# Keeping all seven weight terms, the plain blocks included, in the `tsum` scratch for the later projection passes

A Trainium2 kernel in raw Bass, reviewed for correctness before it was run.

## The reference

~~~python
import jax, jax.numpy as jnp
from jax import lax
import numpy as np
D_MODEL = 1024
BATCH = 1
SEQ = 2048
DEPTH = 2
DEC_BATCH = 8
DEC_SEQ = 16
PAST_LEN = 128
CHUNK = 64
N_PAST_CHUNKS = 8
PAST_BAND = N_PAST_CHUNKS * CHUNK
BAND = (N_PAST_CHUNKS + 1) * CHUNK
MIX_WIDTH = 3 * D_MODEL // 4
X_WIDTH = D_MODEL // 4
D_INNER = MIX_WIDTH + X_WIDTH
HD_A = 64
H_A = MIX_WIDTH // HD_A
REL_CLIP = 128
DK_B = 128
DV_B = 128
H_B = MIX_WIDTH // DK_B
H_X = 4
HD_X = X_WIDTH // H_X
N_MEM = 256
N_MIXERS = 2
N_A = (DEPTH + 1) // 2
N_B = DEPTH // 2
D_PROJ = 3 * MIX_WIDTH + X_WIDTH + D_INNER
EPS = 1e-6
NEG = -1e30
F32 = jnp.float32
kernel_name = 'hybrid_streaming_encoder_step'
def rmsnorm(x, g):
    x32 = x.astype(F32)
    y = x32 * lax.rsqrt(jnp.mean(x32 * x32, axis=-1, keepdims=True) + EPS)
    return (y * g.astype(F32)).astype(x.dtype)
def heads(t, h, d):
    return t.reshape(*t.shape[:-1], h, d)
def rel_bias_lookup(table, dist):
    idx = jnp.clip(dist, -REL_CLIP, REL_CLIP) + REL_CLIP
    return table[:, idx].astype(F32)
def band_attn_prompt(q, k, v, table):
    b, t = q.shape[:2]
    nc = t // CHUNK
    qc = q.reshape(b, nc, CHUNK, H_A, HD_A)
    pad = ((0, 0), (N_PAST_CHUNKS, 0), (0, 0), (0, 0), (0, 0))
    kp = jnp.pad(k.reshape(b, nc, CHUNK, H_A, HD_A), pad)
    vp = jnp.pad(v.reshape(b, nc, CHUNK, H_A, HD_A), pad)
    kb = jnp.concatenate([kp[:, j:j + nc] for j in range(N_PAST_CHUNKS + 1)], axis=2)
    vb = jnp.concatenate([vp[:, j:j + nc] for j in range(N_PAST_CHUNKS + 1)], axis=2)
    s = jnp.einsum('bcqhd,bckhd->bchqk', qc, kb).astype(F32) * (HD_A ** -0.5)
    dist = PAST_BAND + jnp.arange(CHUNK)[:, None] - jnp.arange(BAND)[None, :]
    s = s + rel_bias_lookup(table, dist)
    valid = (jnp.arange(BAND) // CHUNK)[None, :] >= (N_PAST_CHUNKS - jnp.arange(nc))[:, None]
    s = jnp.where(valid[None, :, None, None, :], s, NEG)
    p = jax.nn.softmax(s, axis=-1).astype(v.dtype)
    o = jnp.einsum('bchqk,bckhd->bcqhd', p, vb)
    return o.reshape(b, t, MIX_WIDTH)
def band_attn_sample(q, k, v, k_cache, v_cache, table):
    b, s_len = q.shape[:2]
    L = k_cache.shape[1]
    kk = jnp.concatenate([k_cache.astype(k.dtype), k], axis=1)
    vv = jnp.concatenate([v_cache.astype(v.dtype), v], axis=1)
    s = jnp.einsum('bqhd,bkhd->bhqk', q, kk).astype(F32) * (HD_A ** -0.5)
    dist = L + jnp.arange(s_len)[:, None] - jnp.arange(L + s_len)[None, :]
    s = s + rel_bias_lookup(table, dist)
    p = jax.nn.softmax(s, axis=-1).astype(v.dtype)
    o = jnp.einsum('bhqk,bkhd->bqhd', p, vv)
    return o.reshape(b, s_len, MIX_WIDTH)
def hgrn2_inputs(a, b, c, lb):
    q = heads(a, H_B, DK_B).astype(F32)
    z = heads(b, H_B, DK_B).astype(F32)
    i = heads(c, H_B, DV_B).astype(F32)
    lbh = lb.reshape(H_B, DK_B)
    log_f = jnp.logaddexp(jnp.log(lbh), jnp.log1p(-lbh) + jax.nn.log_sigmoid(z))
    k = (1.0 - lbh) * jax.nn.sigmoid(-z)
    return q, k, i, log_f
def hgrn2_block(S, q, k, i, log_f):
    t = q.shape[1]
    A = jnp.cumsum(log_f, axis=1)
    causal = jnp.tril(jnp.ones((t, t), dtype=bool))
    diff = A[:, :, None] - A[:, None, :]
    decay = jnp.exp(jnp.where(causal[None, :, :, None, None], diff, -jnp.inf))
    attn = jnp.einsum('bthk,btshk,bshk->bhts', q, decay, k)
    o = jnp.einsum('bhts,bshv->bthv', attn, i) + jnp.einsum('bthk,bhkv->bthv', q * jnp.exp(A), S)
    a_last = A[:, -1]
    S_new = jnp.exp(a_last)[..., None] * S + jnp.einsum('bshk,bshv->bhkv', k * jnp.exp(a_last[:, None] - A), i)
    return S_new, o
def hgrn2_prompt(q, k, i, log_f):
    b, t = q.shape[:2]
    nb = t // CHUNK
    def to_blocks(u):
        return u.reshape(b, nb, CHUNK, *u.shape[2:]).swapaxes(0, 1)
    S0 = jnp.zeros((b, H_B, DK_B, DV_B), F32)
    S, o = lax.scan(lambda S, xs: hgrn2_block(S, *xs), S0,
                    (to_blocks(q), to_blocks(k), to_blocks(i), to_blocks(log_f)))
    return S, o.swapaxes(0, 1).reshape(b, t, H_B, DV_B)
def hgrn2_out(o, g, dtype):
    o = rmsnorm(o, g.reshape(H_B, DV_B))
    return o.reshape(*o.shape[:-2], MIX_WIDTH).astype(dtype)
def mem_kv(mem, g, w):
    kv = rmsnorm(mem, g) @ w
    return heads(kv[..., :X_WIDTH], H_X, HD_X), heads(kv[..., X_WIDTH:], H_X, HD_X)
def cross_attn(q, mk, mv):
    s = jnp.einsum('bthd,bmhd->bhtm', q, mk.astype(q.dtype)).astype(F32) * (HD_X ** -0.5)
    p = jax.nn.softmax(s, axis=-1).astype(q.dtype)
    o = jnp.einsum('bhtm,bmhd->bthd', p, mv.astype(q.dtype))
    return o.reshape(*o.shape[:-2], X_WIDTH)
def in_proj(x, g, w):
    p = rmsnorm(x, g) @ w
    m = MIX_WIDTH
    return (p[..., :m], p[..., m:2 * m], p[..., 2 * m:3 * m],
            heads(p[..., 3 * m:3 * m + X_WIDTH], H_X, HD_X), p[..., 3 * m + X_WIDTH:])
def out_proj(x, mix_o, xq, mk, mv, gate, w):
    y = jnp.concatenate([mix_o, cross_attn(xq, mk, mv)], axis=-1) * jax.nn.silu(gate)
    return x + y @ w
def setup_inputs(seed: int = 0) -> dict:
    key = jax.random.key(seed)
    ks = jax.random.split(key, 18)
    band_len = min(PAST_BAND, PAST_LEN)
    def nrm(k, shape, s=1.0):
        return s * jax.random.normal(k, shape, F32)
    return {
        'x_prompt': nrm(ks[0], (BATCH, SEQ, D_MODEL)),
        'x_sample': nrm(ks[1], (DEC_BATCH, DEC_SEQ, D_MODEL)),
        'cache_a_k': nrm(ks[2], (N_A, DEC_BATCH, band_len, H_A, HD_A)),
        'cache_a_v': nrm(ks[3], (N_A, DEC_BATCH, band_len, H_A, HD_A)),
        'state_b': nrm(ks[4], (N_B, DEC_BATCH, H_B, DK_B, DV_B), 0.3),
        'cache_mem_k': nrm(ks[5], (DEPTH, DEC_BATCH, N_MEM, H_X, HD_X)),
        'cache_mem_v': nrm(ks[6], (DEPTH, DEC_BATCH, N_MEM, H_X, HD_X)),
        'mem_prompt': nrm(ks[7], (BATCH, N_MEM, D_MODEL)),
        'ln_g': 1.0 + nrm(ks[8], (DEPTH, D_MODEL), 0.02),
        'w_in': nrm(ks[9], (DEPTH, D_MODEL, D_PROJ), D_MODEL ** -0.5),
        'w_out': nrm(ks[10], (DEPTH, D_INNER, D_MODEL), D_INNER ** -0.5),
        'rel_bias_table': nrm(ks[11], (N_A, H_A, 2 * REL_CLIP + 1), 0.5),
        'lower_bounds': nrm(ks[12], (N_B, MIX_WIDTH)),
        'hgrn_norm_g': 1.0 + nrm(ks[13], (N_B, MIX_WIDTH), 0.02),
        'mem_norm_g': 1.0 + nrm(ks[14], (DEPTH, D_MODEL), 0.02),
        'w_mem_kv': nrm(ks[15], (DEPTH, D_MODEL, 2 * X_WIDTH), D_MODEL ** -0.5),
        'final_g': 1.0 + nrm(ks[16], (D_MODEL,), 0.02),
    }
def reference(x_prompt, x_sample, cache_a_k, cache_a_v, state_b, cache_mem_k, cache_mem_v, mem_prompt,
              ln_g, w_in, w_out, rel_bias_table, lower_bounds, hgrn_norm_g, mem_norm_g, w_mem_kv, final_g):
    lb_all = jnp.cumsum(jax.nn.softmax(lower_bounds.astype(F32), axis=0), axis=0)
    lb_all = lb_all - lb_all[:1]
    xp, xs = x_prompt, x_sample
    ak_p, av_p, sb_p, mk_pl, mv_pl, ak_s, av_s, sb_s = [], [], [], [], [], [], [], []
    for l in range(DEPTH):
        j = l // N_MIXERS
        mk_p, mv_p = mem_kv(mem_prompt, mem_norm_g[l], w_mem_kv[l])
        a_p, b_p, c_p, xq_p, g_p = in_proj(xp, ln_g[l], w_in[l])
        a_s, b_s, c_s, xq_s, g_s = in_proj(xs, ln_g[l], w_in[l])
        if l % N_MIXERS == 0:
            k_p, v_p = heads(b_p, H_A, HD_A), heads(c_p, H_A, HD_A)
            o_p = band_attn_prompt(heads(a_p, H_A, HD_A), k_p, v_p, rel_bias_table[j])
            k_s, v_s = heads(b_s, H_A, HD_A), heads(c_s, H_A, HD_A)
            o_s = band_attn_sample(heads(a_s, H_A, HD_A), k_s, v_s, cache_a_k[j], cache_a_v[j], rel_bias_table[j])
            keep = min(PAST_BAND, k_p.shape[1])
            ak_p.append(k_p[:, -keep:])
            av_p.append(v_p[:, -keep:])
            ak_s.append(k_s)
            av_s.append(v_s)
        else:
            S_p, o = hgrn2_prompt(*hgrn2_inputs(a_p, b_p, c_p, lb_all[j]))
            o_p = hgrn2_out(o, hgrn_norm_g[j], xp.dtype)
            S_s, o = hgrn2_block(state_b[j].astype(F32), *hgrn2_inputs(a_s, b_s, c_s, lb_all[j]))
            o_s = hgrn2_out(o, hgrn_norm_g[j], xs.dtype)
            sb_p.append(S_p.astype(xp.dtype))
            sb_s.append(S_s.astype(state_b.dtype))
        xp = out_proj(xp, o_p, xq_p, mk_p, mv_p, g_p, w_out[l])
        xs = out_proj(xs, o_s, xq_s, cache_mem_k[l], cache_mem_v[l], g_s, w_out[l])
        mk_pl.append(mk_p)
        mv_pl.append(mv_p)
    y_prompt = rmsnorm(xp, final_g)
    y_sample = rmsnorm(xs, final_g)
    return (y_prompt, y_sample, jnp.stack(ak_p), jnp.stack(av_p), jnp.stack(sb_p), jnp.stack(mk_pl), jnp.stack(mv_pl),
            jnp.stack(ak_s), jnp.stack(av_s), jnp.stack(sb_s))
_drawn_inputs = setup_inputs
def setup_inputs(seed=0):
    import zlib
    import numpy as np
    out = dict(_drawn_inputs(seed))
    spreads = {}
    factors = {'hgrn_norm_g': 6.024, 'mem_norm_g': 2.773, 'final_g': 2.858}
    for name, (base, spread) in spreads.items():
        noise = np.random.default_rng([zlib.crc32(name.encode()), seed]).standard_normal(out[name].shape)
        drawn = base * np.exp(spread * noise) if base else spread * noise
        out[name] = __import__('jax').numpy.asarray(drawn.astype(out[name].dtype))
    for name, factor in factors.items():
        out[name] = (out[name] * factor).astype(out[name].dtype)
    return out
~~~

## The kernel before

This version passed the check below.

Parts that the change does not touch are left out, as marked.

~~~python
from contextlib import ExitStack
import concourse.bass as bass
from concourse import mybir
F32 = mybir.dt.float32
F32R = mybir.dt.float32r
U32 = mybir.dt.uint32
ALU = mybir.AluOpType
ACT = mybir.ActivationFunctionType
AX_X = mybir.AxisListType.X
P = 128
D = 1024
KD = D // P
SEQ = 2048
NT = SEQ // P
TS = NT
NTOK = SEQ + P
SB, SL = 8, 16
MIX = 768
MG = MIX // P
HA, HD = 12, 64
HX = 4
NMEM = 256
XW = HX * HD
NG = (3 * MIX + XW + D) // P
CHUNK = 64
BAND = 640
CLIP = 128
EPS = 1e-6
DEPTH = 2
BIG = 1e30
GQ, GK, GV, GX, GG = 0, MG, 2 * MG, 3 * MG, 3 * MG + 2
HALF, SHALF = 2 * P, P // 2
PASSES, TERMS, WPAIRS = NT // 4, 7, NG // 2
STEPS = TERMS * WPAIRS
ORDER = [0, 1, 2] + list(range(GG // 2, NG // 2)) + list(range(3, GG // 2))
def place(step):
    p, r = divmod(step, STEPS)
    c, j = divmod(r, TERMS)
    return p, c, j
def scale_of(c, l):
    g = 2 * ORDER[c]
    return -HD ** -0.5 if GX <= g < GG or g < GK and l == 0 else 1.0
BLOCKS = [(0, 512), (512, 512), (1024, 384), (1408, 384), (1792, 384)]
NBLK = len(BLOCKS)
# ... lines 45 to 59 left out
class Semaphores:
# ... lines 61 to 64 left out
    def __call__(self, name):
        self.held.append(self.ctx.enter_context(self.nc.semaphore(name)))
        return self.held[-1]
    def software(self, name):
        return self._software.enter_context(self.nc.semaphore(name))
# ... lines 70 to 82 left out
class Ahead:
    def __init__(self, sem, name):
        self.sem, self.loads = sem(name), []
    def issue(self, sp):
        for out, src in self.loads:
            sp.dma_start(out, src).then_inc(self.sem, 16)
    def wait(self, eng):
        eng.wait_ge(self.sem, 16 * len(self.loads))
class Keep:
# ... lines 92 to 95 left out
    def borrow(self, nc):
        with ExitStack() as shadow:
            self.wkv = [shadow.enter_context(nc.sbuf_tensor(f"bg_wkvb{i}", [P, 2, 2 * XW], F32)) for i in range(2)]
            self.sq = shadow.enter_context(nc.sbuf_tensor("bg_sq", [P, D], mybir.dt.bfloat16))
# ... lines 100 to 105 left out
class Early:
    COUNT, TILES = 5, [TS, 0, 1, 2, 3]
    def __init__(self, nc, sem, sb_far, small, w_in, neg_half):
# ... lines 109 to 111 left out
        self.first.buf = sb_far("pj1_wraw0", [P, KD, 2 * P])
        self.first.loads = [(self.first.buf[:], w_in[1].rearrange("(k p) (c n) -> c p k n", p=P, n=2 * P)[ORDER[0]])]
        self.junk = sb_far("np_junk", [P, D], mybir.dt.bfloat16)
        self.ss, self.ms, self.rs = small
# ... lines 116 to 137 left out
class Sample:
    STEPS = 4
# ... lines 140 to 187 left out
class Halves:
    SLOTS = TERMS + 2
    SUMS = {0: ((0, 0), (1, 1), ALU.add), 2: ((1, 0), (0, 0), ALU.subtract), 4: ((0, 1), (1, 1), ALU.subtract),
            5: ((0, 0), (0, 1), ALU.add), 6: ((1, 0), (1, 1), ALU.add)}
    PLAIN = {1: (0, 0), 3: (1, 1)}
    def __init__(self, nc, sem, l):
        self.nc, self.l = nc, l
        self.sum, self.hi, self.lo = {}, {}, {}
        self.s_raw, self.s_hi, self.s_lo, self.s_add = (sem(f"x{l}_{n}") for n in ("raw", "hi", "lo", "add"))
    def slot(self, i, sb, shadowed):
        n, l = HALF + (SHALF if i < TERMS else 0), self.l
        self.hi[i] = sb(f"x{l}_hi{i}", [P, 4, n], F32R)
        with ExitStack() as shadow:
            self.sum[i] = shadowed(shadow)(f"x{l}_sum{i}", [P, 4, n])
        self.lo[i] = sb(f"x{l}_lo{i}", [P, 4, n], F32R)
    def raws(self, sb, shadowed):
# ... lines 204 to 212 left out
    def of(self, store, p, j):
        return store[(TERMS * p + j) % self.SLOTS][:, :, 0:self.width(p)]
    def source(self, p, j):
        if p == 0:
            return self.raw0[self.PLAIN[j]][:] if j in self.PLAIN else self.of(self.sum, p, j)
        return self.of(self.sum, p, j) if j == 0 else {1: self.raw[0, 0], 2: self.raw[1, 0], 3: self.raw[1, 1],
                                                       4: self.raw[0, 1], 5: self.raw[0, 0], 6: self.spare}[j]
    MADE = {0: {0: 1, 2: 2, 4: 3, 5: 4, 6: 5}, 1: {0: 1, 6: 2, 2: 3, 5: 4, 4: 5}}
    def add(self, nc, dve, p, j):
        a, b, op = self.SUMS[j]
        raw = self.raw if p else self.raw0
        if p:
            dve.wait_ge(self.s_add, 5 * p + self.MADE[1][j] - 1)
            if j == 5:
                dve.wait_ge(self.s_lo, TERMS * p + 2)
        nc.vector.tensor_tensor(self.source(p, j), raw[a][:], raw[b][:], op).then_inc(self.s_add, 1)
    def high(self, nc, act, p, j):
        if j in self.SUMS:
            act.wait_ge(self.s_add, 5 * p + self.MADE[min(p, 1)][j])
        nc.scalar.copy(self.of(self.hi, p, j), self.source(p, j)).then_inc(self.s_hi, 1)
    def low(self, nc, dve, p, j):
        dve.wait_ge(self.s_hi, TERMS * p + j + 1)
        nc.vector.tensor_tensor(self.of(self.lo, p, j), self.source(p, j), self.of(self.hi, p, j).bitcast(F32),
                                ALU.subtract).then_inc(self.s_lo, 1)
class Terms:
    SUMS = {0: ((0, 0), (1, 1), ALU.add), 1: ((1, 0), (1, 1), ALU.add), 3: ((0, 0), (0, 1), ALU.add),
            5: ((1, 0), (0, 0), ALU.subtract), 6: ((0, 1), (1, 1), ALU.subtract)}
    PLAIN = {2: (1, 1), 4: (0, 0)}
    ON_DVE, ON_POOL = (0, 1, 3), (5, 6)
    def __init__(self, sem, l, w_in, tsum):
        self.l, self.tsum = l, tsum
        self.pairs = w_in[l].rearrange("(k p) (c n) -> c p k n", p=P, n=2 * P)
        self.raw, self.first = [], []
        self.hi, self.lo, self.sum = {}, {}, {}
        self.s_w = [sem.software(f"pj{l}_w{i}") for i in range(2)]
        self.s_dve, self.s_pool, self.s_hi, self.s_lo, self.s_mm = (sem(f"pj{l}_{n}") for n in ("wdve", "wpool", "wh", "wl", "mm"))
        self.s_tst = {j: sem(f"pj{l}_tst{j}") for j in self.SUMS}
        self.s_tld = [sem(f"pj{l}_tld{j}") for j in range(TERMS)]
    def raws(self, buf, ahead):
        self.raw.append(buf)
        self.first.append(ahead)
        ahead.loads = [(buf[:], self.pairs[ORDER[len(self.raw) - 1]])]
    def term(self, j, sb, shadowed):
        l = self.l
        self.hi[j] = sb(f"pj{l}_wh{j}", [P, 4, P], F32R)
        with ExitStack() as shadow:
            self.sum[j] = shadowed(shadow)(f"pj{l}_wt{j}", [P, 4, P])
        self.lo[j] = sb(f"pj{l}_wl{j}", [P, 4, P], F32R)
    def raw_of(self, c, at):
        r, k = at
        return self.raw[c % 2][:, 4 * k:4 * k + 4, r * P:(r + 1) * P]
    def source(self, step):
        p, c, j = place(step)
        return self.raw_of(c, self.PLAIN[j]) if p == 0 and j in self.PLAIN else self.sum[j][:]
    def loaded(self, eng, c):
        if c < 2:
            self.first[c].wait(eng)
        else:
            eng.wait_ge(self.s_w[c % 2], 16 * (c // 2))
    def summed(self, eng, c, j):
        if j in self.ON_DVE:
            eng.wait_ge(self.s_dve, len(self.ON_DVE) * c + self.ON_DVE.index(j) + 1)
        else:
            eng.wait_ge(self.s_pool, len(self.ON_POOL) * c + self.ON_POOL.index(j) + 1)
    def add(self, nc, eng, step):
        _, c, j = place(step)
        a, b, op = self.SUMS[j]
        self.loaded(eng, c)
        wait(eng, self.s_mm, step - TERMS + 1)
        on, done = (nc.vector, self.s_dve) if j in self.ON_DVE else (nc.gpsimd, self.s_pool)
        on.tensor_tensor(self.sum[j][:], self.raw_of(c, a), self.raw_of(c, b), op).then_inc(done, 1)
    def keep(self, sp, step):
        _, c, j = place(step)
        self.summed(sp, c, j)
        sp.dma_start(self.tsum[c, j], self.sum[j][:]).then_inc(self.s_tst[j], 16)
    def fetch(self, sp, step):
        p, c, j = place(step)
        sp.wait_ge(self.s_mm, step - TERMS + 1)
        if j in self.PLAIN:
            r, k = self.PLAIN[j]
            src = self.pairs[ORDER[c]][:, 4 * k:4 * k + 4, r * P:(r + 1) * P]
        else:
            if p == 1:
                sp.wait_ge(self.s_tst[j], 16 * (c + 1))
            src = self.tsum[c, j]
        sp.dma_start(self.sum[j][:], src).then_inc(self.s_tld[j], 16)
    def high(self, nc, act, step):
        p, c, j = place(step)
        if p > 0:
            act.wait_ge(self.s_tld[j], 16 * ((p - 1) * WPAIRS + c + 1))
        elif j in self.PLAIN:
            self.loaded(act, c)
            wait(act, self.s_mm, step - TERMS + 1)
        else:
            self.summed(act, c, j)
        nc.scalar.mul(self.hi[j][:], self.source(step), scale_of(c, self.l)).then_inc(self.s_hi, 1)
    def low(self, nc, dve, step):
        p, c, j = place(step)
        dve.wait_ge(self.s_hi, step + 1)
        if p == 0 and j in self.SUMS:
            dve.wait_ge(self.s_tst[j], 16 * (c + 1))
        nc.vector.scalar_tensor_tensor(out=self.lo[j][:], in0=self.source(step), scalar=scale_of(c, self.l),
                                       in1=self.hi[j][:].bitcast(F32), op0=ALU.mult, op1=ALU.subtract).then_inc(self.s_lo, 1)
class Room:
    WIDE = 2 * (HALF + SHALF)
    def outs(self, l, sb):
        self.out = [sb(f"pj{l}_out{i}", [P, 2, self.WIDE]) for i in range(2)]
        self.sig = sb(f"pj{l}_sig", [P, 2, self.WIDE])
    def sums(self, l, sb):
        self.ss, self.ms, self.rs = (sb(f"pj{l}_{n}", [P, 4 * (PASSES - 1)]) for n in ("ss", "ms", "rs"))
class Chain:
    def __init__(self, eng, sem):
        self.eng, self.sem, self.n = eng, sem, 0
    def __call__(self, ins):
        self.n += 1
        ins.then_inc(self.sem, 1)
        self.eng.wait_ge(self.sem, self.n)
def hybrid_encoder(nc, x_prompt, x_sample, cache_a_k, cache_a_v, state_b, cache_mem_k, cache_mem_v, mem_prompt,
                   ln_g, w_in, w_out, rel_bias_table, lower_bounds, hgrn_norm_g, mem_norm_g, w_mem_kv, final_g,
# ... lines 332 to 334 left out
    with top, nc.allow_non_contiguous_dma(reason="channel vectors onto partitions, and the small bias table"):
        def dram(name, shape):
            return nc.dram_tensor(name, shape, F32, kind="Internal").ap()
        def sb_in(ctx):
            return lambda name, shape, dt=F32: ctx.enter_context(nc.sbuf_tensor(name, shape, dt))
        def sb_far_in(ctx):
            return lambda name, shape, dt=F32: ctx.enter_context(nc.sbuf_tensor(name, shape, dt, side="right"))
        def ps_in(ctx):
            return lambda name, shape, dt=F32: ctx.enter_context(nc.psum_tensor(name, shape, dt))
# ... lines 344 to 347 left out
        x_mid = dram("x_mid", (NT + 1, P, D))
        tsum = dram("tsum", (WPAIRS, TERMS, P, 4, P))
        ext_row = dram("ext_row", (HA, 768))
        ext = dram("ext", (HA, P, 768))
# ... lines 352 to 366 left out
        with ExitStack() as ctx:
            with Semaphores(nc, software) as sem:
# ... lines 369 to 376 left out
                x.raws(sb0, sb_in)
                w = Terms(sem, 0, w_in, tsum)
                w.raws(sb0("pj0_wraw0", [P, KD, 2 * P]), Ahead(sem, "pj0_first0"))
                keep.borrow_more(sb_in)
# ... lines 381 to 385 left out
        with Semaphores(nc, software) as sem3, ExitStack() as memory:
            with ExitStack() as outer:
                with Semaphores(nc, software) as sem1:
# ... lines 389 to 395 left out
                    with ExitStack() as ctx:
                        sb1, far1 = sb_in(ctx), sb_far_in(ctx)
                        x = Halves(nc, sem1, 1)
                        w = Terms(sem1, 1, w_in, tsum)
                        room = Room()
                        for i in (8, 7):
# ... lines 402 to 427 left out
def begin(nc, sem, sb_in, ps_in, v, x, w, x_of, keep):
# ... lines 429 to 431 left out
    RING, PIECES, PER = 3, 8, 2
    order = [TS, 0, "m0", "m1", 1, 2, 3]
    S_ALL = len(order)
    s_in = [sem(f"bg_in{i}") for i in range(RING)]
    HELD = [0, 1, 2, 3, 0, 1, 0, 1]
# ... lines 437 to 444 left out
    def mem_before(s):
        return sum(is_mem(i) for i in range(s))
    def mem_rows(s):
        return int(order[s][1])
    LAST = S_ALL - 1
# ... lines 450 to 452 left out
    def raws_before(s):
        return sum(4 if order[i] == TS else 2 for i in range(s) if not is_mem(i))
    x.evacuated = raws_before(S_ALL)
    with ExitStack() as ctx:
# ... lines 457 to 464 left out
        TP = [[ps(f"bg_tp{i}{h}", [P, 512]) for h in range(2)] for i in range(2)]
        KV = [ps(f"bg_kv{i}", [P, 512]) for i in range(4)]
        with nc.Block() as block:
            @block.sync
            def _(sp):
                def load(s):
                    if s >= RING:
                        sp.wait_ge(s_tp, 2 * (s - RING) + 2)
                    if is_mem(s):
                        t = mem_rows(s)
                        src = v["mem_prompt"][0, t * P:(t + 1) * P]
                    else:
                        src = x_of(order[s])
                    sp.dma_start(xt[s % RING][:], src).then_inc(s_in[s % RING], 16)
                def piece(j):
                    l, c = divmod(j, PIECES // DEPTH)
# ... lines 481 to 516 left out
            def _(act):
                at = 0
                for src, n in ((v["ln_g"], DEPTH * KD), (v["mem_norm_g"], DEPTH * KD), (v["hgrn_norm_g"], MG),
                               (v["lower_bounds"], MG)):
                    act.dma_start(gall[at:at + n], src.rearrange("l (k p) -> (l k) p", p=P)).then_inc(s_gall, 16)
                    at += n
                act.dma_start(tab[:], v["rel_bias_table"][0]).then_inc(s_tab, 16)
# ... lines 524 to 688 left out
def project(nc, l, sem, ps_in, v, x, w, x_of, proj, keep, room, early, samp):
    ident, g_ln, neg_half = v["ident"], v["g_ln"], v["neg_half"]
    ALL, TILES = PASSES * STEPS, 4 * (PASSES - 1)
    s_cp, s_cb, s_sig, s_post = (sem(f"pj{l}_{n}") for n in ("cp", "cb", "sig", "post"))
    s_mm = w.s_mm
    s_st = samp.s_store if l else [sem(f"pj{l}_st{i}") for i in range(2)]
    s_st2 = samp.s_store2 if l else None
    s_rawa = sem(f"pj{l}_rawa")
    s_in = [sem.software(f"pj{l}_in{i}") for i in range(2)]
    s_sq, s_ms, s_rs, s_xn, s_tp = (sem(f"pj{l}_{n}") for n in ("sq", "ms", "rs", "xn", "tp"))
    TURNS = [(0, 0), (1, 0), (2, 0), (0, 1), (3, 1), (4, 1), (3, 0), (4, 0), (1, 1), (2, 1)]
    ON_ACT = [(2, 0), (4, 1), (4, 0), (2, 1)]
    if l:
        x.evacuated = 8
    RAWS, TURNED = x.evacuated, len(TURNS) * l
# ... lines 704 to 708 left out
    def kind_of(c):
        g = 2 * ORDER[c]
        return gate if g >= GG else forget if l and GK <= g < GV else plain
    COUNT = {plain: 0, gate: 1, forget: 2}
    def pair(step):
        return step // TERMS
    def before(q):
        p, c = divmod(q, WPAIRS)
        return sum(2 * COUNT[kind_of(i)] * (p + (i < c)) for i in range(WPAIRS))
    def each(q):
        return COUNT[kind_of(q % WPAIRS)]
    def gates_stored(q):
        return 16 * sum(1 + 2 * (i < WPAIRS) for i in range(q) if kind_of(i % WPAIRS) == forget)
    def stored(q):
        return 16 * sum(1 + 2 * (i < WPAIRS) for i in range(q % 2, q + 1, 2))
    with ExitStack() as ctx:
        ps = ps_in(ctx)
        if room is None:
            room, sb = Room(), v["sb_in"](ctx)
            room.nat = [sb(f"pj{l}_nat{i}", [P, D]) for i in range(2)]
            room.outs(l, sb)
            room.junk = sb(f"pj{l}_junk", [P, D], mybir.dt.bfloat16)
            room.sums(l, sb)
        WIDE, nat, out, sig, junk, ss, ms, rs = (
            room.WIDE, room.nat, room.out, room.sig, room.junk, room.ss, room.ms, room.rs)
        B1, B3, B4 = (ps(f"pj{l}_acc{i}", [P, 512]) for i in (1, 3, 4))
        B52, B76 = (ps(f"pj{l}_acc{i}", [P, 2, 512]) for i in (52, 76))
        TP = ps(f"pj{l}_tp", [P, 512])
        SPACE = [B1[:], B3[:], B4[:], B52[:, 0], B52[:, 1], B76[:, 0], B76[:, 1], TP[:]]
        BANK = [B1[:], B52[:, 1], B4[:], B52[:, 0], B3[:], B76[:, 1], B76[:, 0]]
# ... lines 739 to 751 left out
        with nc.Block() as block:
            @block.sync
            def _(sp):
                def store(q):
# ... lines 756 to 758 left out
                    else:
                        sp.wait_ge(s_post, before(q) + 2 * each(q))
                    groups = slice(2 * ORDER[c], 2 * ORDER[c] + 2)
                    if kind_of(c) == forget:
                        place_in(v["kgate"][groups.start - GK:groups.stop - GK], sig, p, s_st2)
                    place_in(proj[groups], out[q % 2], p, s_st[q % 2])
                def place_in(to, buf, p, s_done):
                    sp.dma_start(to[:, :, 2 * HALF * p:2 * HALF * (p + 1)].rearrange("g p n -> p g n"),
                                 buf[:, :, SHALF:SHALF + 2 * HALF]).then_inc(s_done, 16)
                    if p == 0:
                        for row in range(2):
                            ends = bass.AP(buf[:].tensor, WIDE * row, [[2 * WIDE, P], [WIDE - SHALF, 2], [1, SHALF]])
                            sp.dma_start(to[row, :, SEQ:NTOK].rearrange("p (h n) -> p h n", h=2), ends).then_inc(s_done, 16)
                def load_sample(c, j):
                    tok = slice(SEQ, NTOK)
                    if (c, j) == (1, 2):
                        for i in range(2):
                            sp.wait_ge(s_st[i], stored(WPAIRS - 2 + i))
                        sp.wait_ge(s_st2, gates_stored(WPAIRS))
                        sp.wait_ge(x.s_lo, TERMS * PASSES)
                        sp.wait_ge(s_tp, TURNED + 2 * TILES)
                        sp.wait_ge(s_mm, STEPS * (PASSES - 1))
                    for at, buf, src, s_in in (((1, 2), samp.q, proj[GQ:GQ + MG, :, tok], samp.s_ld),
                                               ((1, 5), samp.f, proj[GK:GK + MG, :, tok], samp.s_ld),
                                               ((2, 2), samp.k, v["kgate"][:, :, tok], samp.s_ld),
                                               ((2, 5), samp.iT, proj[GV:GV + MG, :, tok], samp.s_li),
                                               ((3, 2), samp.xq[:].rearrange("p g n -> p (g n)"), proj[GX:GX + 2, :, tok], samp.s_lx)):
                        if (c, j) == at:
                            sp.dma_start(buf.rearrange("p (h n) -> p h n", n=P), src.rearrange("g p n -> p g n")).then_inc(s_in, 16)
                    if 3 < c < 8 and j in (2, 5):
                        i = 2 * (c - 4) + j // 4
                        mk = v["cache_mem_k"][l].rearrange("b (t p) h d -> p (b t) (h d)", p=P)
                        sp.dma_start(samp.raw[:, 2 * i:2 * i + 2], mk[:, 2 * i:2 * i + 2]).then_inc(samp.s_lk[i // 4], 16)
                if l:
                    early.left(sp, v["s_stx"])
                    w.first[1].issue(sp)
                    for j in (0, 1, 3):
                        w.keep(sp, j)
                w.keep(sp, 5)
                w.keep(sp, 6)
                for t in range(ALL + 2 * TERMS):
                    step = t - 1 + TERMS
                    if t >= 1 and STEPS <= step < ALL:
                        w.fetch(sp, step)
                    step = t - 3 + TERMS
                    if t >= 3 and step < STEPS and step % TERMS in w.SUMS:
                        w.keep(sp, step)
                    if t >= 9 and (t - 9) % TERMS == 0 and pair(t - 9) < PASSES * WPAIRS and not each(pair(t - 9)):
                        store(pair(t - 9))
                    if t >= 11 and (t - 11) % TERMS == 0 and pair(t - 11) < PASSES * WPAIRS and each(pair(t - 11)):
                        store(pair(t - 11))
                    if l and place(t)[0] == PASSES - 1:
                        load_sample(*place(t)[1:])
                if l == 0:
                    for i in range(2):
                        sp.wait_ge(s_st[i], stored(PASSES * WPAIRS - 2 + i))
                    sp.wait_ge(keep.s_ext, 16 * HA)
            @block.gpsimd
            def _(pool):
                def load_raw(c):
                    pool.wait_ge(w.s_dve, len(w.ON_DVE) * (c - 1))
                    pool.wait_ge(w.s_pool, len(w.ON_POOL) * (c - 1))
                    pool.wait_ge(w.s_lo, TERMS * (c - 2) + 5)
                    pool.dma_start(w.raw[c % 2][:], w.pairs[ORDER[c]]).then_inc(w.s_w[c % 2], 16)
                def load_tile(i):
                    if i == 0 and l:
                        pool.wait_ge(s_tp, TURNED)
                    wait(pool, s_tp, TURNED + 2 * (i - 1) if i > 1 else 0)
                    pool.dma_start(nat[i % 2][:], x_of(4 + i)).then_inc(s_in[i % 2], 16)
                if l:
                    early.left(pool, v["s_stx"])
                for j in w.ON_POOL:
                    w.add(nc, pool, j)
                for t in range(ALL):
                    step = t - 1 + TERMS
                    if t >= 1 and step < STEPS and step % TERMS in w.ON_POOL:
                        w.add(nc, pool, step)
                    p, c, j = place(t)
                    if p == 0 and j == 2 and c + 2 < WPAIRS:
                        load_raw(c + 2)
                    if p < PASSES - 1:
                        if (c, j) in ((0, 3), (1, 3), (3, 3), (5, 3)):
                            load_tile(4 * p + (c + 1) // 2)
                        if c in (1, 3, 5, 7) and j == 4:
                            i = 4 * p + c // 2
                            pool.wait_ge(s_ms, i + 1)
                            nc.gpsimd.tensor_tensor(rs[:, i:i + 1], ms[:, i:i + 1], neg_half[:, 0:1], ALU.pow).then_inc(s_rs, 1)
            @block.scalar
            def _(act):
                def copy(step):
                    q, j = divmod(step, TERMS)
                    n = x.width(q // WPAIRS)
                    act.wait_ge(s_mm, step + 1)
                    if j == 0:
                        if q >= 2:
                            act.wait_ge(s_st[q % 2], stored(q - 2))
                        nc.scalar.copy(halves(q, 0, 0, "both"), twice(BANK[0][:, 0:n], n)).then_inc(s_cp, 1)
# ... lines 856 to 904 left out
                for t in range(ALL + 2 * TERMS):
                    if l == 0 and STEPS <= t < STEPS + TERMS * HA and t % TERMS == 2:
                        keep.widen(act, v["ext"], v["ext_row"], (t - STEPS) // TERMS)
                    if t >= 1 and t - 1 < ALL and (t - 1) % TERMS in (0, 1, 3):
                        copy(t - 1)
                    step = t - 2 + TERMS
                    if t >= 2 and step < STEPS:
                        w.high(nc, act, step)
                    step = t - 3 + TERMS
                    if STEPS <= step < ALL:
                        w.high(nc, act, step)
                    for row, lag in ((1, 8), (0, 9)):
# ... lines 917 to 920 left out
                    if p < PASSES - 1:
# ... lines 922 to 929 left out
                        for at, term in ((2, 2), (3, 3), (4, 4), (5, 5), (6, 6)):
                            if (c, j) == (WPAIRS - 1, at):
                                act.wait_ge(s_mm, STEPS * (p + 1) - TERMS + term - 1)
                                x.high(nc, act, p + 1, term)
                    if l and p == PASSES - 1 and j == 5 and 6 <= c < 6 + samp.STEPS:
                        samp.carry(nc, act, c - 5)
            @block.vector
            def _(dve):
# ... lines 938 to 955 left out
                def gated(q, row):
# ... lines 957 to 962 left out
                    else:
                        g = 2 * ORDER[q % WPAIRS] + row - GK
                        dve.wait_ge(s_sig, n + 2)
                        nc.vector.tensor_scalar(sig[:, row, cols], sig[:, row, cols], lb1[:, g:g + 1], None, ALU.mult).then_inc(s_post, 1)
# ... lines 967 to 1017 left out
                for t in range(ALL + 2 * TERMS):
                    if t >= 1 and t - 1 < ALL and (t - 1) % TERMS in (2, 3, 4, 6):
                        combine(t - 1)
                    step = t - 1 + TERMS
                    if t >= 1 and step < STEPS and step % TERMS in w.ON_DVE:
                        w.add(nc, dve, step)
                    step = t - 5 + TERMS
                    if t >= 5 and step < STEPS:
                        w.low(nc, dve, step)
                    step = t - 4 + TERMS
                    if STEPS <= step < ALL:
                        w.low(nc, dve, step)
                    for row, lag in ((1, 9), (0, 10)):
# ... lines 1031 to 1057 left out
                    if l and p == PASSES - 1 and (c, j) == (5, 5):
                        samp.product(nc, dve)
                    if l and p == PASSES - 1 and j == 5 and 6 <= c < 6 + samp.STEPS:
                        samp.step(nc, dve, c - 5)
            @block.tensor
# ... lines 1063 to 1105 left out
class Next:
    MASKED = 6
# ... lines 1108 to 1121 left out
    def load_tile(self, sp, proj, kgate, t):
        for buf, src in ((self.q, self.cols(proj, GQ, MG, t)), (self.f, self.cols(proj, GK, MG, t)), (self.k, self.cols(kgate, 0, MG, t))):
            sp.dma_start(buf[:].rearrange("p (h n) -> p h n", n=P), src).then_inc(self.s_ldt, 16)
    def load_gate(self, sp, proj, t):
        sp.dma_start(self.gate[:, 0:3], self.cols(proj, GG, 3, t)).then_inc(self.s_ldg, 16)
        sp.dma_start(self.gate[:, 4:7], self.cols(proj, GG + 3, 3, t)).then_inc(self.s_ldg, 16)
        sp.dma_start(self.gate[:, 3:KD:4], self.cols(proj, GG + MG, 2, t)).then_inc(self.s_ldg, 16)
def sample_mix(nc, sem, sb_in, sb_far_in, ps_in, v, o_s, woh, wol, samp, ahead):
    ident, proj, seqmask, neg_half = v["ident"], v["proj"], v["seqmask"], v["neg_half"]
    l, LEVELS, QUADS, QR, H3 = 1, 5, 4, 32, MG // 2
    OWN, ROWS = 5, [4, 5, 6, 7, 0, 1, 2, 3]
# ... lines 1133 to 1142 left out
    with ExitStack() as ctx:
# ... lines 1144 to 1164 left out
        XA = ps("sm_X", [P, 4 * 512])
        X = [XA[:, 512 * i:512 * (i + 1)] for i in range(4)]
        TP = [ps(f"sm_TP{i}", [P, 512]) for i in range(2)]
        OB = ps("sm_OB", [P, 1024])
# ... lines 1169 to 1178 left out
        with nc.Block() as block:
# ... lines 1180 to 1237 left out
            def _(pe):
                def level(i):
# ... lines 1240 to 1251 left out
                    ins.then_inc(s_lv, 1)
                def six(src, s_done):
                    for c in range(2):
                        for h, hs, at in heads_of(c):
                            ins = nc.tensor.transpose(TP[c][:, at], src[:, hs], ident[:])
                    ins.then_inc(s_done, 1)
                def keys_turn(b):
# ... lines 1259 to 1500 left out
def prompt_band(nc, l, sem, sb_in, sb_far_in, ps_in, v, early):
    ident, proj, mem_kT, mem_v, seqmask = (v[n] for n in ("ident", "proj", "mem_kT", "mem_v", "seqmask"))
    PAIRS, RING, LOW = KD, 5, 3
    TILES = NT + 1
    U_ALL = TILES * PAIRS
    XP, QUADS, QR = HX // 2, 4, 32
    SWIDE = 2 * P + P
# ... lines 1508 to 1520 left out
    with ExitStack() as ctx:
# ... lines 1522 to 1547 left out
        SC = [ps(f"pb_SC{h}", [P, 1024]) for h in range(2)]
        TP = ps("pb_TP", [P, 1024])
        OB = ps("pb_OB", [P, 512])
        OP = ps("pb_OP", [P, 512])
# ... lines 1552 to 1556 left out
        KEYS = [own, late, [own[0]], [late[0]], [vspare[:, 0]], [own[0]], [late[0]], [vspare[:, 1]]]
        VALS = [[vspare[:, 0], vspare[:, 1]], [vspare[:, 2], kspare], [own[1]], [late[1]], [vspare[:, 1]], [own[1]], [late[1]],
# ... lines 1559 to 1579 left out
        def rounds_before(p):
            return sum(rounds(i) for i in range(p))
        def gate_loads(job):
            return 16 * (job // 2 + 1) + (16 if job % 2 == 0 else 0)
        def chunks(p):
            return {2: (0,), 3: (1,), 4: (2,), 5: (3,), 6: (4, 5), 7: (6, 7)}.get(p, ())
        with nc.Block() as block:
            @block.sync
            def _(sp):
# ... lines 1589 to 1607 left out
                def load_x(job):
                    wait(sp, s_stx[job % 2], 16 * (job // 2))
                    sp.dma_start(xt[job % 2][:], v["x_of"](tile_of(job))).then_inc(s_ldx[job % 2], 16)
                def cached(bufs, src, g, s_in):
                    n = 2 * SB // len(bufs) if len(bufs) == 2 else SB
                    for i, buf in enumerate(bufs):
                        part = src[:, i * n:(i + 1) * n, g * P:(g + 1) * P]
                        if len(buf.shape) == 4:
                            part = part.rearrange("p (a b) n -> p a b n", a=2)
# ... lines 1617 to 1753 left out
            def _(pe):
                def keys_turn(p):
                    for r in range(rounds(p)):
# ... lines 1757 to 1761 left out
                        for i in range(4):
                            j = 4 * r + i
                            src = KEYS[p][j // 8][:, j % 8]
                            ins = nc.tensor.transpose(OP[:, i * P:(i + 1) * P], src, ident[:])
                        ins.then_inc(s_kt, 1)
                def scores_sample(u, p):
# ... lines 1768 to 1845 left out
                def values_sample(p):
# ... lines 1847 to 1854 left out
                    for qd in range(QUADS):
                        at = qd * QR
                        for i in range(n):
                            if p < XP:
                                j = (2 * qd + i // 2) * 2 + i % 2
                                if p == 1 and j >= 8:
                                    src = kspare[:, (j - 8) // 4, (j - 8) % 4]
                                else:
                                    src = VALS[p][j // 8][:, j % 8]
                            else:
                                src = VALS[p][0][:, 2 * qd + i]
                            for h in range(2):
                                ins = nc.tensor.matmul(OB[HD * h:HD * h + HD, slot + at:slot + at + QR], src[:, h * HD:(h + 1) * HD],
                                                       pt[h][:, i * P + at:i * P + at + QR],
                                                       start=(p < XP and i == 0),
                                                       stop=(i == n - 1 and (p < XP or qd == QUADS - 1)))
                    return ins
                def values(u):
# ... lines 1873 to 1892 left out
                    ins.then_inc(s_pv, 1)
                def six(src):
                    for g in range(MG):
                        at = (g % 3) * P + 512 * (g // 3)
                        ins = nc.tensor.transpose(TP[:, at:at + P], src(g), ident[:])
                    return ins
                def turn_values(T):
# ... lines 1900 to 2075 left out
            def _(act):
                def exp(u, h):
# ... lines 2078 to 2082 left out
                    n = tiles_of(T, p) * P
                    src = SC[h] if is_cross(T, p) else se[u % 2][h]
                    nc.scalar.activation(se[u % 2][h][:, 0:n], src[:, 0:n], ACT.Exp, bias=mn[:, at:at + 1], scale=-1.0,
                                         accum_out=tot[:, at:at + 1]).then_inc(s_exp, 1)
# ... lines 2087 to 2145 left out
def prompt_hgrn(nc, l, sem, sb_in, ps_in, v, o_s, woh, wol, ahead):
    ident, proj, mem_kT, mem_v, neg_half = (v[n] for n in ("ident", "proj", "mem_kT", "mem_v", "neg_half"))
    LEVELS, MASKED, STEPS, CHUNKS, LATE = 8, Next.MASKED, 7, 2 * KD, 12
    JOBS = NT + 1
# ... lines 2150 to 2162 left out
    with ExitStack() as ctx:
# ... lines 2164 to 2186 left out
        SC = [ps(f"hg_SC{i}", [P, 512]) for i in range(3)]
        TP = ps("hg_TP", [P, 1024])
        OB = [ps(f"hg_OB{i}", [P, 512]) for i in range(2)]
        OP = ps("hg_OP", [P, 512])
        GROUPS = (0, 1, 2, 6, 3, 4, 5, 7)
# ... lines 2192 to 2211 left out
        with nc.Block() as block:
            @block.sync
            def _(sp):
# ... lines 2215 to 2220 left out
                def load_tile(t):
                    sp.wait_ge(s_lv, 2 * LEVELS * (t - 1) + 4)
                    sp.wait_ge(s_st, STEPS * (t - 1) + 1)
                    sp.wait_ge(s_ca, STEPS * (t - 1) + 1)
                    ahead.load_tile(sp, proj, v["kgate"], t)
                def load_gate(job):
# ... lines 2227 to 2292 left out
            N_INIT = 3
            @block.tensor
            def _(pe):
# ... lines 2296 to 2308 left out
                def level(t, i, c):
# ... lines 2310 to 2314 left out
                    else:
                        pe.wait_ge(s_st, STEPS * t + i - 1)
                        pe.wait_ge(s_ca, STEPS * t + i - 1)
                    sc = claim(t, (i, c))
                    for h, hs, at in heads_of(c):
# ... lines 2320 to 2391 left out
                def turn_keys(t):
                    pe.wait_ge(s_st, STEPS * t + STEPS)
                    pe.wait_ge(s_ca, STEPS * t + STEPS)
                    pe.wait_ge(s_rb, t + 1)
                    pe.wait_ge(s_xa, t + 1)
# ... lines 2397 to 2477 left out
            def _(dve):
# ... lines 2479 to 2527 left out
                def step(t, i):
                    m = 1 << (i - 1)
                    if i == 1:
                        dve.wait_ge(s_q1, t + 1)
                        wait(dve, s_ca, STEPS * t)
                    else:
                        dve.wait_ge(s_st, STEPS * t + i - 1)
                        dve.wait_ge(s_ca, STEPS * t + i - 1)
                    n = MIX // (2 * m)
                    tot_m = two(tm[m], 1)
# ... lines 2538 to 2624 left out
            def _(act):
                def carry(t, i):
# ... lines 2627 to 2629 left out
                    else:
                        act.wait_ge(s_st, STEPS * t + i - 1)
                        act.wait_ge(s_ca, STEPS * t + i - 1)
                    nc.scalar.copy(two(qm[2 * m], m)[:, :, 0], two(qm[m], m)[:, :, 0])
                    nc.scalar.copy(two(km[2 * m], m)[:, :, 1], two(km[m], m)[:, :, 1]).then_inc(s_ca, 1)
# ... lines 2635 to 2706 left out
_INS = ['x_prompt', 'x_sample', 'cache_a_k', 'cache_a_v', 'state_b', 'cache_mem_k', 'cache_mem_v', 'mem_prompt',
        'ln_g', 'w_in', 'w_out', 'rel_bias_table', 'lower_bounds', 'hgrn_norm_g', 'mem_norm_g', 'w_mem_kv', 'final_g']
_OUTS = [(1, 2048, 1024), (8, 16, 1024), (1, 1, 512, 12, 64), (1, 1, 512, 12, 64), (1, 1, 6, 128, 128),
         (2, 1, 256, 4, 64), (2, 1, 256, 4, 64), (1, 8, 16, 12, 64), (1, 8, 16, 12, 64), (1, 8, 6, 128, 128)]
def kernel(**inputs):
# ... lines 2712 to 2717 left out
    for name in _INS:
        a = _np.ascontiguousarray(inputs[name])
        arrays[f"in_{name}_dram"] = a
        args.append(nc.dram_tensor(f"in_{name}_dram", a.shape, _mybir.dt.from_np(a.dtype), kind="ExternalInput").ap())
    for i, shape in enumerate(_OUTS):
        args.append(nc.dram_tensor(f"out_{i}_dram", shape, F32, kind="ExternalOutput").ap())
# ... lines 2724 to 2727 left out
~~~

## The change

The projection uses seven weight terms per column pair: five block sums and two plain blocks of `w_in`. Until now only the sums were written to `tsum` in pass 0, and the later passes fetched the plain blocks from `w_in` with a strided read. Now pass 0 stores the plain blocks straight from the raw weight buffer too, so every later fetch is one read of a contiguous `tsum` block. `s_tst` grows to seven semaphores, and `load_raw` waits for the plain stores before it overwrites a raw buffer.

~~~diff
--- before.py
+++ after.py
@@ -245,9 +245,9 @@
         self.raw, self.first = [], []
         self.hi, self.lo, self.sum = {}, {}, {}
         self.s_w = [sem.software(f"pj{l}_w{i}") for i in range(2)]
         self.s_dve, self.s_pool, self.s_hi, self.s_lo, self.s_mm = (sem(f"pj{l}_{n}") for n in ("wdve", "wpool", "wh", "wl", "mm"))
-        self.s_tst = {j: sem(f"pj{l}_tst{j}") for j in self.SUMS}
+        self.s_tst = {j: sem(f"pj{l}_tst{j}") for j in range(TERMS)}
         self.s_tld = [sem(f"pj{l}_tld{j}") for j in range(TERMS)]
     def raws(self, buf, ahead):
         self.raw.append(buf)
         self.first.append(ahead)
@@ -282,21 +282,19 @@
         on, done = (nc.vector, self.s_dve) if j in self.ON_DVE else (nc.gpsimd, self.s_pool)
         on.tensor_tensor(self.sum[j][:], self.raw_of(c, a), self.raw_of(c, b), op).then_inc(done, 1)
     def keep(self, sp, step):
         _, c, j = place(step)
-        self.summed(sp, c, j)
-        sp.dma_start(self.tsum[c, j], self.sum[j][:]).then_inc(self.s_tst[j], 16)
+        if j in self.PLAIN:
+            self.loaded(sp, c)
+        else:
+            self.summed(sp, c, j)
+        sp.dma_start(self.tsum[c, j], self.source(step)).then_inc(self.s_tst[j], 16)
     def fetch(self, sp, step):
         p, c, j = place(step)
         sp.wait_ge(self.s_mm, step - TERMS + 1)
-        if j in self.PLAIN:
-            r, k = self.PLAIN[j]
-            src = self.pairs[ORDER[c]][:, 4 * k:4 * k + 4, r * P:(r + 1) * P]
-        else:
-            if p == 1:
-                sp.wait_ge(self.s_tst[j], 16 * (c + 1))
-            src = self.tsum[c, j]
-        sp.dma_start(self.sum[j][:], src).then_inc(self.s_tld[j], 16)
+        if p == 1:
+            sp.wait_ge(self.s_tst[j], 16 * (c + 1))
+        sp.dma_start(self.sum[j][:], self.tsum[c, j]).then_inc(self.s_tld[j], 16)
     def high(self, nc, act, step):
         p, c, j = place(step)
         if p > 0:
             act.wait_ge(self.s_tld[j], 16 * ((p - 1) * WPAIRS + c + 1))
@@ -791,18 +789,18 @@
                         sp.dma_start(samp.raw[:, 2 * i:2 * i + 2], mk[:, 2 * i:2 * i + 2]).then_inc(samp.s_lk[i // 4], 16)
                 if l:
                     early.left(sp, v["s_stx"])
                     w.first[1].issue(sp)
-                    for j in (0, 1, 3):
+                    for j in (0, 1, 3, 2, 4):
                         w.keep(sp, j)
                 w.keep(sp, 5)
                 w.keep(sp, 6)
                 for t in range(ALL + 2 * TERMS):
                     step = t - 1 + TERMS
                     if t >= 1 and STEPS <= step < ALL:
                         w.fetch(sp, step)
                     step = t - 3 + TERMS
-                    if t >= 3 and step < STEPS and step % TERMS in w.SUMS:
+                    if t >= 3 and step < STEPS:
                         w.keep(sp, step)
                     if t >= 9 and (t - 9) % TERMS == 0 and pair(t - 9) < PASSES * WPAIRS and not each(pair(t - 9)):
                         store(pair(t - 9))
                     if t >= 11 and (t - 11) % TERMS == 0 and pair(t - 11) < PASSES * WPAIRS and each(pair(t - 11)):
@@ -818,8 +816,10 @@
                 def load_raw(c):
                     pool.wait_ge(w.s_dve, len(w.ON_DVE) * (c - 1))
                     pool.wait_ge(w.s_pool, len(w.ON_POOL) * (c - 1))
                     pool.wait_ge(w.s_lo, TERMS * (c - 2) + 5)
+                    for j in w.PLAIN:
+                        pool.wait_ge(w.s_tst[j], 16 * (c - 1))
                     pool.dma_start(w.raw[c % 2][:], w.pairs[ORDER[c]]).then_inc(w.s_w[c % 2], 16)
                 def load_tile(i):
                     if i == 0 and l:
                         pool.wait_ge(s_tp, TURNED)
~~~

## The check

The check is the build for the chip, then a run in the instruction-level simulator with its race detector on. The run must end, and the outputs must be finite and agree with the reference within bounds. The ways it can end:

A. it passes
B. a data race: two accesses to the same memory (SBUF, PSUM or DRAM) that nothing orders, a PSUM bank conflict among them
C. a semaphore race: a wait that different increments can meet, or an increment or clear that is not ordered with a wait and can change what the wait sees
D. deadlock or hang: instructions wait on each other for ever, whether the build finds the cycle, the simulator stops, or the run times out
E. NaN or inf turns up in an output or on the way
F. wrong values: finite, but they differ from the reference by more than the check allows
G. a read of memory that was never written or still holds another tile's data, or an access out of bounds
H. the build refuses the kernel: no space, an operand or instruction that the hardware rules do not allow, or a check of the builder such as low-precision accumulation
I. the chip stops the program with an error

## The review, before the run

Constants: NG = 28, so WPAIRS = 14, STEPS = 98 and PASSES = 4. Plain terms are j = 2 and j = 4.

**Who writes `tsum[c, 2]` and `tsum[c, 4]` (least trusted).** Every later pass now reads them: `sp.dma_start(self.sum[j][:], self.tsum[c, j])`.
- The sync loop keeps `step = t - 3 + TERMS` for t >= 3, so it starts at step 7 and covers only c = 1..13.
- Steps 0..6 must be kept before the loop. Layer 1 does so with `for j in (0, 1, 3, 2, 4)` under `if l:`, then `w.keep(sp, 5)` and `w.keep(sp, 6)`.
- Layer 0 reaches only 5 and 6 in `project`. Its 0, 1 and 3 must be kept in `begin`, whose body is not shown and is not changed.
- The old `keep` could not take a plain term: `s_tst` had no key 2 or 4, and `summed` would call `ON_POOL.index(2)`. So the unchanged `begin` almost certainly keeps no plain term.

For layer 0, `tsum[0, 2]` and `tsum[0, 4]` are then never written.

**Consequence by numbers, layer 0.** `s_tst[2]` receives 13 × 16 = 208.
- Pass 1, c = 0, step 100: the wait is for 16, which the store of c = 1 satisfies. The fetch copies unwritten DRAM into `sum[2]`. The simulator fills such memory with NaN. `nc.scalar.mul(self.hi[j][:], ...)` takes it in, and matmuls follow.
- Pass 1, c = 13, step 191: the wait is for 16 × 14 = 224 against 208. The sync engine would stop there for ever.

The NaN comes about 91 steps before the stall. If the simulator lets NaN pass, the first visible failure is the hang.

**`load_raw` in layer 0.** It waits for `16 * (c - 1)`. With c = 0 missing, that means the stores of pairs 1..c-1. For c = 2 it needs step 11, which sync issues at t = 7. The pool's own adds for pair 1 come after this wait, but those keeps follow step 11 on sync, so no cycle forms here.

**Semaphore order where all stores exist (layer 1).** The store of pair c waits for `loaded(c)`, and `load_raw(c)` has waited only for the stores up to c-2. By these two waits alone, the stores of c-1 and c could both be in flight on one `s_tst[j]`; what the keeps of the sum terms between them wait for is not traced here. If so, `load_raw(c+1)`, waiting for `16 * c`, could be met by increments of either. The DMA page of the Trainium skill warns of two DMAs in flight sharing a semaphore. Sum terms avoid this, because `low` waits for their store before the buffer turns over; plain terms have no such wait. In layer 0 the shifted count happens to serialise the stores, so this doubt does not arise there.

**Checked and sound.**
- Raw buffer reuse: `for j in w.PLAIN` intends to hold the overwrite until pair c-2 is stored. Apart from the shared-semaphore doubt the count is right.
- Last raw buffers: pass 1 waits for every store, so nothing reads raw after that.
- Shapes: `raw_of` gives [P, 4, P] in F32, the same as `tsum[c, j]`; `source(step)` picks it for plain terms at p = 0.
- Fetch target: `sp.wait_ge(self.s_mm, step - TERMS + 1)` still guards `sum[j]` and is unchanged.
- Passes 2 and 3 need no new wait, since the same sync queue waited in pass 1.
- Numerics are unchanged: the same plain values and scales.
- Two more semaphores per layer; a limit is unlikely to bind.

Chances: A 4%, B 3%, C 13%, D 28%, E 34%, F 1%, G 14%, H 2%, I 1%.

Forecast: E.

## The result

The version produced NaN or inf.

~~~text
NonfiniteError: tsum has 65536 nan elements, 100%
~~~

## The repair

A later version passed the same check. Against the failing version:

~~~diff
--- before.py
+++ after.py
@@ -786,18 +786,21 @@
                     if 3 < c < 8 and j in (2, 5):
                         i = 2 * (c - 4) + j // 4
                         mk = v["cache_mem_k"][l].rearrange("b (t p) h d -> p (b t) (h d)", p=P)
                         sp.dma_start(samp.raw[:, 2 * i:2 * i + 2], mk[:, 2 * i:2 * i + 2]).then_inc(samp.s_lk[i // 4], 16)
                 if l:
                     early.left(sp, v["s_stx"])
                     w.first[1].issue(sp)
                     for j in (0, 1, 3, 2, 4):
                         w.keep(sp, j)
+                else:
+                    w.keep(sp, 2)
+                    w.keep(sp, 4)
                 w.keep(sp, 5)
                 w.keep(sp, 6)
                 for t in range(ALL + 2 * TERMS):
                     step = t - 1 + TERMS
                     if t >= 1 and STEPS <= step < ALL:
                         w.fetch(sp, step)
                     step = t - 3 + TERMS
                     if t >= 3 and step < STEPS:
                         w.keep(sp, step)
~~~

## Why

**The fault.** Every later pass now reads the plain terms (j = 2 and j = 4) from scratch: `sp.dma_start(self.sum[j][:], self.tsum[c, j])`. The only writer of `tsum` in the code printed is `keep`. In layer 0, `keep` is never called for steps 2 and 4, which are the plain terms of pair c = 0.

The sync loop keeps `step = t - 3 + TERMS` from t = 3 on, so its first step is 7. Its widened condition `if t >= 3 and step < STEPS:` therefore covers pairs 1 to 13 only.

Steps 0 to 6 must be kept ahead of the loop. Layer 1 lists the plain steps in `for j in (0, 1, 3, 2, 4):` under `if l:`. Layer 0 reaches only `w.keep(sp, 5)` and `w.keep(sp, 6)` there.

The change does not touch `begin`. Under the old code no call could have kept a plain step: `s_tst` had keys only for `self.SUMS`, and `summed` would have called `self.ON_POOL.index(j)` with 2 or 4.

**How the message arises.** On sync, the last keep is step 97, at t = 93. At t = 94, `fetch` takes step 100, which is p = 1, c = 0, j = 2.

Its guard is `sp.wait_ge(self.s_tst[j], 16 * (c + 1))`, here 16. `s_tst[2]` gets 13 × 16 = 208 in layer 0, so the store of pair 1 already satisfies the wait. The wait counts stores and does not name a block.

The fetch then reads `tsum[0, 2]`, which no instruction wrote, and the simulator fills it with NaN. One block is [P, 4, P] = 128 × 4 × 128 = 65536 elements, which matches "65536 nan elements, 100%": a whole block, all of it unwritten. `tsum` itself has 14 × 7 such blocks.

**A second failure behind it (not run).** At step 191 (p = 1, c = 13, j = 2) the wait is for 16 × 14 = 224, and the count ends at 208. Sync would wait for ever. Term 4 has the same shortfall.

**The repair.** The `else:` branch with `w.keep(sp, 2)` and `w.keep(sp, 4)` is the whole repair.
- It writes `tsum[0, 2]` and `tsum[0, 4]` in layer 0, which removes the NaN.
- It brings `s_tst[2]` and `s_tst[4]` to 14 × 16 = 224, which removes the stall behind it.
- It gives the counts their meaning back: `16 * (c + 1)` in pass 1 now counts pair c itself, and `16 * (c - 1)` in `load_raw` counts pairs 0 to c-2.

It cures the fault and does not hide it. The rest of the change (`keep`, `fetch`, `s_tst` and the new waits in `load_raw`) stands unaltered in the passing version.

**Not settled.** The message names neither layer nor term. Layer 0 follows from the code and from where the repair was made; j = 2 follows from sync's order, step 100 before step 102.

## On a chip

Yes. By the code's counts, layer 0 would project pair 0 in pass 1 with whatever bytes lay in `tsum[0, 2]` and `tsum[0, 4]`, and sync would then wait for 224 on a semaphore that stops at 208, so the kernel would hang. This rests on the code; the Trainium skill's page on debugging hangs lists unsatisfiable semaphore waits as a cause, and no chip run is shown.

## The review in hindsight

The review was right in letter and cause. The deciding step was to ask who keeps steps 0 to 6 in each layer: "The sync loop keeps `step = t - 3 + TERMS` for t >= 3, so it starts at step 7 and covers only c = 1..13." It then showed that the unchanged `begin` could not have kept a plain term, since the old `keep` had no semaphore for one.

Putting the two consequences in order separated E from D: the wait for 16 at step 100 passes on pair 1's store, 91 steps before the wait for 224 that cannot pass.

One small flaw: it followed the NaN on through `nc.scalar.mul` to the matmuls, while the tool named `tsum` itself, the source of the fetch. The 28% for D fits its clause that the simulator might let NaN pass, which it did not do here.

Its other worry, two stores in flight on one `s_tst[j]`, was not reported in the passing version.

## What to carry to other kernels

When a read moves from an input to a scratch buffer, list every block the reads name and find the write of each one, per layer and per branch. Look first at steps handled ahead of a pipelined loop, since widening the loop's condition does not reach them. A semaphore that counts stores does not say which block was stored: with the first store missing, early waits can pass on a later block's store, and a wait for the full count can never be met. Comparing the total of increments with the largest wait, per layer, exposes such a shortfall, though not which block is missing.
